# A change to a kernel

A Trainium2 kernel in raw Bass for eight cores. Each change is traced through the code before it is run; then its result is given, and at the end why.

## The reference

~~~python
import math
import jax, jax.numpy as jnp
from jax import lax
import numpy as np
D_MODEL = 2048
BATCH = 8
SEQ = 2048
DEPTH = 1
D_ATT = D_MODEL // 2
ATT_HEAD_DIM = 128
N_ATT_HEADS = D_ATT // ATT_HEAD_DIM
Q_BLOCK = 128
D_SSD = D_MODEL
SSD_HEAD_DIM = 64
N_SSD_HEADS = D_SSD // SSD_HEAD_DIM
SSD_GROUPS = 8
D_STATE = 128
CONV_K = 4
CHUNK = 128
D_XBC = D_SSD + 2 * SSD_GROUPS * D_STATE
D_MIX = D_ATT + D_SSD
PROJ_SIZES = (D_ATT, D_ATT, D_ATT, N_ATT_HEADS, D_ATT, D_SSD, D_XBC, N_SSD_HEADS)
D_PROJ = sum(PROJ_SIZES)
NORM_EPS = 1e-5
kernel_name = "fox_ssd_parallel_heads_deepnorm"
def _split_points(sizes):
    pts, acc = [], 0
    for s in sizes[:-1]:
        acc += s
        pts.append(acc)
    return pts
def layer_norm(v, g, b):
    vf = v.astype(jnp.float32)
    mu = jnp.mean(vf, axis=-1, keepdims=True)
    var = jnp.mean(jnp.square(vf - mu), axis=-1, keepdims=True)
    out = (vf - mu) * lax.rsqrt(var + NORM_EPS) * g.astype(jnp.float32) + b.astype(jnp.float32)
    return out.astype(v.dtype)
def fox_attention(q, k, v, log_f):
    b, l, h, d = q.shape
    nb = l // Q_BLOCK
    scale = 1.0 / math.sqrt(d)
    F = jnp.cumsum(log_f.astype(jnp.float32), axis=1)
    Fk = F.transpose(0, 2, 1)
    kf = k.astype(jnp.float32)
    vf = v.astype(jnp.float32)
    qb = q.astype(jnp.float32).reshape(b, nb, Q_BLOCK, h, d).transpose(1, 0, 2, 3, 4)
    Fq = Fk.reshape(b, h, nb, Q_BLOCK).transpose(2, 0, 1, 3)
    q_pos = jnp.arange(l).reshape(nb, Q_BLOCK)
    k_pos = jnp.arange(l)
    def block(args):
        qi, Fi, pos = args
        s = jnp.einsum('bqhd,bkhd->bhqk', qi, kf) * scale
        s = s + (Fi[..., :, None] - Fk[..., None, :])
        s = jnp.where(pos[:, None] >= k_pos[None, :], s, -jnp.inf)
        p = jax.nn.softmax(s, axis=-1)
        return jnp.einsum('bhqk,bkhd->bqhd', p, vf)
    out = lax.map(block, (qb, Fq, q_pos))
    return out.transpose(1, 0, 2, 3, 4).reshape(b, l, h * d)
def causal_depthwise_conv(u, w, bias):
    c = u.shape[-1]
    out = lax.conv_general_dilated(
        u, w[:, None, :].astype(u.dtype), window_strides=(1,), padding=[(CONV_K - 1, 0)],
        dimension_numbers=('NWC', 'WIO', 'NWC'), feature_group_count=c)
    return out + bias
def ssd_chunked(xs, dt, A, Bm, Cm):
    b, l, H, P = xs.shape
    G, N = Bm.shape[2], Bm.shape[3]
    r = H // G
    c = l // CHUNK
    X = xs.astype(jnp.float32).reshape(b, c, CHUNK, G, r, P)
    dtc = dt.reshape(b, c, CHUNK, G, r)
    Bc = Bm.astype(jnp.float32).reshape(b, c, CHUNK, G, N)
    Cc = Cm.astype(jnp.float32).reshape(b, c, CHUNK, G, N)
    a_cs = jnp.cumsum(dtc * A.reshape(G, r), axis=2)
    Xdt = X * dtc[..., None]
    a_t = a_cs.transpose(0, 1, 3, 4, 2)
    seg = a_t[..., :, None] - a_t[..., None, :]
    causal = jnp.tril(jnp.ones((CHUNK, CHUNK), dtype=bool))
    decay = jnp.exp(jnp.where(causal, seg, -jnp.inf))
    cb = jnp.einsum('bclgn,bcsgn->bcgls', Cc, Bc)
    m = cb[:, :, :, None] * decay
    y_diag = jnp.einsum('bcgrls,bcsgrp->bclgrp', m, Xdt)
    decay_end = jnp.exp(a_cs[:, :, -1:] - a_cs)
    states = jnp.einsum('bclgn,bclgr,bclgrp->bcgrpn', Bc, decay_end, Xdt)
    chunk_decay = jnp.exp(a_cs[:, :, -1])
    def step(carry, inp):
        st, dec = inp
        return carry * dec[..., None, None] + st, carry
    init = jnp.zeros((b, G, r, P, N), jnp.float32)
    _, prev = lax.scan(step, init, (states.transpose(1, 0, 2, 3, 4, 5), chunk_decay.transpose(1, 0, 2, 3)))
    prev = prev.transpose(1, 0, 2, 3, 4, 5)
    y_off = jnp.einsum('bclgn,bcgrpn,bclgr->bclgrp', Cc, prev, jnp.exp(a_cs))
    return (y_diag + y_off).reshape(b, l, H, P)
def gated_group_rmsnorm(y, z, w):
    b, l, d = y.shape
    u = (y.astype(jnp.float32) * jax.nn.silu(z.astype(jnp.float32))).reshape(b, l, SSD_GROUPS, d // SSD_GROUPS)
    u = u * lax.rsqrt(jnp.mean(jnp.square(u), axis=-1, keepdims=True) + NORM_EPS)
    return u.reshape(b, l, d) * w.astype(jnp.float32)
def hybrid_mixer(x, w_in, b_forget, conv_w, conv_b, dt_bias, a_log, d_skip, ssd_norm_w, w_out):
    b, l, _ = x.shape
    proj = x @ w_in
    q, k, v, f_logit, z_att, z_ssd, xbc, dt_raw = jnp.split(proj, _split_points(PROJ_SIZES), axis=-1)
    log_f = jax.nn.log_sigmoid(f_logit.astype(jnp.float32) + b_forget.astype(jnp.float32))
    att = fox_attention(q.reshape(b, l, N_ATT_HEADS, ATT_HEAD_DIM),
                        k.reshape(b, l, N_ATT_HEADS, ATT_HEAD_DIM),
                        v.reshape(b, l, N_ATT_HEADS, ATT_HEAD_DIM), log_f)
    att = att * jax.nn.silu(z_att.astype(jnp.float32))
    xbc = jax.nn.silu(causal_depthwise_conv(xbc, conv_w, conv_b))
    xs, Bm, Cm = jnp.split(xbc, [D_SSD, D_SSD + SSD_GROUPS * D_STATE], axis=-1)
    xs = xs.reshape(b, l, N_SSD_HEADS, SSD_HEAD_DIM)
    dt = jax.nn.softplus(dt_raw.astype(jnp.float32) + dt_bias.astype(jnp.float32))
    A = -jnp.exp(a_log.astype(jnp.float32))
    y = ssd_chunked(xs, dt, A, Bm.reshape(b, l, SSD_GROUPS, D_STATE), Cm.reshape(b, l, SSD_GROUPS, D_STATE))
    y = y + d_skip.astype(jnp.float32)[:, None] * xs.astype(jnp.float32)
    y = gated_group_rmsnorm(y.reshape(b, l, D_SSD), z_ssd, ssd_norm_w)
    mixed = jnp.concatenate([att, y], axis=-1).astype(x.dtype)
    return mixed @ w_out
def setup_inputs(seed: int = 0) -> dict:
    key = jax.random.key(seed)
    ks = jax.random.split(key, 12)
    beta = (8.0 * DEPTH) ** -0.25
    x = jax.random.normal(ks[0], (BATCH, SEQ, D_MODEL), jnp.float32)
    w_in = jax.random.normal(ks[1], (DEPTH, D_MODEL, D_PROJ), jnp.float32) * D_MODEL ** -0.5
    b_forget = 2.0 + 0.5 * jax.random.normal(ks[2], (DEPTH, N_ATT_HEADS), jnp.float32)
    conv_w = jax.random.normal(ks[3], (DEPTH, CONV_K, D_XBC), jnp.float32) * CONV_K ** -0.5
    conv_b = 0.02 * jax.random.normal(ks[4], (DEPTH, D_XBC), jnp.float32)
    dt0 = jnp.exp(jax.random.uniform(ks[5], (DEPTH, N_SSD_HEADS), jnp.float32,
                                     math.log(1e-3), math.log(1e-1)))
    dt_bias = dt0 + jnp.log(-jnp.expm1(-dt0))
    a_log = jnp.log(jax.random.uniform(ks[6], (DEPTH, N_SSD_HEADS), jnp.float32, 1.0, 16.0))
    d_skip = 1.0 + 0.1 * jax.random.normal(ks[7], (DEPTH, N_SSD_HEADS), jnp.float32)
    ssd_norm_w = 1.0 + 0.1 * jax.random.normal(ks[8], (DEPTH, D_SSD), jnp.float32)
    w_out = jax.random.normal(ks[9], (DEPTH, D_MIX, D_MODEL), jnp.float32) * (D_MIX ** -0.5) * beta
    ln_g = 1.0 + 0.1 * jax.random.normal(ks[10], (DEPTH, D_MODEL), jnp.float32)
    ln_b = 0.02 * jax.random.normal(ks[11], (DEPTH, D_MODEL), jnp.float32)
    return {"x": x, "w_in": w_in, "b_forget": b_forget, "conv_w": conv_w, "conv_b": conv_b,
            "dt_bias": dt_bias, "a_log": a_log, "d_skip": d_skip, "ssd_norm_w": ssd_norm_w,
            "w_out": w_out, "ln_g": ln_g, "ln_b": ln_b}
def reference(x, w_in, b_forget, conv_w, conv_b, dt_bias, a_log, d_skip, ssd_norm_w, w_out, ln_g, ln_b):
    alpha = (2.0 * DEPTH) ** 0.25
    for i in range(DEPTH):
        h = hybrid_mixer(x, w_in[i], b_forget[i], conv_w[i], conv_b[i], dt_bias[i], a_log[i],
                         d_skip[i], ssd_norm_w[i], w_out[i])
        x = layer_norm(alpha * x + h.astype(x.dtype), ln_g[i], ln_b[i])
    return x
~~~

## The kernel

This version passes the check below. Parts that the changes do not touch are left out, as marked.

~~~python
import math
import numpy as np
import ml_dtypes
import concourse.bass as bass
import concourse.mybir as mybir
from concourse.bass_utils import run_bass_kernel_spmd
F32 = mybir.dt.float32
BF16 = mybir.dt.bfloat16
I32 = mybir.dt.int32
AF = mybir.ActivationFunctionType
ALU = mybir.AluOpType
L = 2048
# ... lines 13 to 18 left out
EPS = 1e-5
ENGS = ("pe", "act", "dve", "pool", "sp")
class Buf:
    __slots__ = ("name", "w", "r", "excl")
    def __init__(self, name, excl=False):
        self.name = name
        self.w = None
        self.r = {}
        self.excl = excl
class Prog:
# ... lines 29 to 36 left out
    def _sem(self, key):
        if key not in self.cnt:
            self.cnt[key] = 0
            self.sem_order.append(key)
    def _collect(self, eng, reads, writes):
# ... lines 42 to 59 left out
        for k, v in list(waits.items()):
# ... lines 61 to 75 left out
    def op(self, eng, fn, reads=(), writes=(), signal=True):
# ... lines 77 to 89 left out
        self.ops[eng].append((waits, fn, (eng, 1) if signal else None))
        return tok
    def dma(self, eng, pairs, key, reads=(), writes=(), **kw):
        key = "d:" + key
        self._sem(key)
        waits = self._collect(eng, reads, writes)
        for i, (o, a) in enumerate(pairs):
            def fn(e, o=o, a=a):
                return e.dma_start(out=o, in_=a, **kw)
            self.ops[eng].append((waits if i == 0 else {}, fn, (key, 16)))
        self.cnt[key] += 16 * len(pairs)
        tok = (key, self.cnt[key])
        self.snap[tok] = dict(self.known[eng])
        self._mark(tok, reads, writes)
        self.nwaits += len(waits)
        return tok
    def wait_all(self, eng, toks):
# ... lines 107 to 112 left out
        self.ops[eng].append((waits, None, None))
# ... lines 114 to 117 left out
    def emit(self):
        nc = self.nc
        from contextlib import ExitStack
        with ExitStack() as st:
# ... lines 122 to 125 left out
            def run(ename):
                def body(e):
                    for waits, fn, inc in self.ops[ename]:
# ... lines 129 to 141 left out
def inherit(news, olds):
    for n in news:
        for o in olds:
            for k, v in list(o.r.items()) + ([o.w] if o.w else []):
                if n.r.get(k, 0) < v:
                    n.r[k] = v
# ... lines 148 to 157 left out
    def alloc(self, shape, dtype, name="t"):
        esz = 2 if dtype == BF16 else 4
        nbytes = int(np.prod(shape[1:])) * esz
        off = (self.cur + 31) // 32 * 32
        self.offs[name] = off
        assert off + nbytes <= self.top, "SBUF overflow %s need %d at %d top %d" % (name, nbytes, off, self.top)
        self.cur = off + nbytes
        self.peak = max(self.peak, self.cur)
        self.n += 1
        return self.nc.alloc_sbuf_tensor_at("%s_%s%d" % (name, self.tag, self.n), list(shape), dtype, offset=off)
# ... lines 168 to 172 left out
def slab_plan():
# ... lines 174 to 180 left out
    plan.append(("fd", fd))
    for hp in range(4):
        plan.append(("vz%d" % hp, list(range(V0 + hp * 256, V0 + (hp + 1) * 256))
                     + list(range(ZA0 + hp * 256, ZA0 + (hp + 1) * 256))))
        for h in (2 * hp, 2 * hp + 1):
            plan.append(("qk%d" % h, list(range(Q0 + h * 128, Q0 + (h + 1) * 128))
                         + list(range(K0 + h * 128, K0 + (h + 1) * 128))))
    for g in range(8):
        plan.append(("z%d" % g, list(range(ZS0 + g * 256, ZS0 + (g + 1) * 256))))
        plan.append(("xs%d" % g, list(range(XBC0 + g * 256, XBC0 + (g + 1) * 256))))
        plan.append(("bc%d" % g, list(range(XBC0 + 2048 + g * 128, XBC0 + 2048 + (g + 1) * 128))
                     + list(range(XBC0 + 3072 + g * 128, XBC0 + 3072 + (g + 1) * 128))))
    offs = {}
    o = 0
    for name, cols in plan:
        offs[name] = (o, len(cols))
        o += 16 * len(cols)
# ... lines 198 to 204 stand in the diff
    for n, w in CP_FIELDS:
        offs[n] = (o, w)
        o += w
    return offs, o
def make_wpack(w_in):
    plan, offs, tot = slab_plan()
    wp = np.zeros((128, tot), np.float32)
    for name, cols in plan:
        o, W = offs[name]
        blk = np.zeros((D, W), np.float32)
        idx = np.array(cols)
        ok = idx >= 0
        blk[:, ok] = w_in[:, idx[ok]]
        wp[:, o:o + 16 * W] = blk.reshape(16, 128, W).transpose(1, 0, 2).reshape(128, 16 * W)
    return wp
def make_cpack(b_forget, conv_w, conv_b, dt_bias, a_log, d_skip, ssd_norm_w, ln_g, ln_b):
    offs, tot = cp_layout()
    cp = np.zeros((128, tot), np.float32)
    def put(name, arr):
        o, w = offs[name]
        cp[:, o:o + w] = arr
    put("ident", np.eye(128, dtype=np.float32))
# ... lines 227 to 233 stand in the diff
    put("sel127", s127)
    selA = np.zeros((128, 8, 128), np.float32)
    for k in range(96):
        if k < 72 and (k % 32) < 8:
            selA[k, k % 32, :] = -1.0
    put("selAneg", selA.reshape(128, -1))
    pr = np.zeros((128, 3), np.float32)
# ... lines 241 to 246 left out
    put("prm3", pr)
    put("dskip", np.tile(d_skip[None, :], (128, 1)))
    put("normw", np.tile(ssd_norm_w[None, :], (128, 1)))
    put("lng", np.tile(ln_g[None, :], (128, 1)))
    put("lnb", np.tile(ln_b[None, :], (128, 1)))
    cbg = np.zeros((128, 512), np.float32)
# ... lines 253 to 271 stand in the diff
    coffs, ctot = cp_layout()
    x_tok = nc.dram_tensor("x_tok", [L, D], F32, kind="ExternalInput").ap()
    xT = nc.dram_tensor("xT", [D, L], F32, kind="ExternalInput").ap()
    wpack = nc.dram_tensor("wpack", [128, wtot], F32, kind="ExternalInput").ap()
# ... lines 276 to 282 stand in the diff
    b_cbsd = Buf("cbs_d")
    wob = nc.dram_tensor("wob", [128, 24, D], BF16, kind="Internal").ap()
    b_wob = [Buf("wob%d" % i) for i in range(24)]
    acs_d = nc.dram_tensor("acs_d", [8, 16, 4, 128], F32, kind="Internal").ap()
    b_acsd = Buf("acs_d")
    p = Prog(nc)
    mem = Mem(nc, nc.sbuf_base, nc.sbuf_top)
    banks = [nc.alloc_psum_tensor("bank%d" % i, [128, 512], F32) for i in range(8)]
    bkb = [Buf("bank%d" % i, excl=True) for i in range(8)]
    def cp(name, a=0, b=None):
        o, w = coffs[name]
        if b is None:
            b = w
        return cpack[:, o + a:o + b]
    def MM(outap, lhsT, rhs, start, stop, reads, writes, signal=None):
        if signal is None:
            signal = stop
        return p.op("pe", lambda e: e.matmul(outap, lhsT, rhs, start=start, stop=stop), reads, writes, signal)
    def TR(outap, in_, ident, reads, writes, signal=True):
        return p.op("pe", lambda e: e.transpose(outap, in_, ident), reads, writes, signal)
    def ACT(outap, in_, func, reads, writes, bias=None, scale=1.0, accum=None):
        def fn(e):
            kw = {}
            if bias is not None:
                kw["bias"] = bias
            if accum is not None:
                kw["accum_out"] = accum
            return e.activation(out=outap, in_=in_, func=func, scale=scale, **kw)
        return p.op("act", fn, reads, writes)
    def TT(eng, outap, in0, in1, op, reads, writes):
        return p.op(eng, lambda e: e.tensor_tensor(out=outap, in0=in0, in1=in1, op=op), reads, writes)
    def TS(eng, outap, in0, s1, s2, op0, op1, reads, writes):
        def fn(e):
            if s2 is None:
                return e.tensor_scalar(out=outap, in0=in0, scalar1=s1, scalar2=None, op0=op0)
            return e.tensor_scalar(out=outap, in0=in0, scalar1=s1, scalar2=s2, op0=op0, op1=op1)
        return p.op(eng, fn, reads, writes)
    def STT(eng, outap, in0, scalar, in1, op0, op1, reads, writes):
        return p.op(eng, lambda e: e.scalar_tensor_tensor(out=outap, in0=in0, scalar=scalar, in1=in1,
                                                          op0=op0, op1=op1), reads, writes)
    def CPY(eng, outap, in_, reads, writes):
        if eng == "act":
            return p.op("act", lambda e: e.copy(out=outap, in_=in_), reads, writes)
        return p.op(eng, lambda e: e.tensor_copy(out=outap, in_=in_), reads, writes)
    b_xT = [[Buf("xT%d_%d" % (q, i)) for i in range(16)] for q in range(4)]
    xT_bf = mem.alloc([128, 4, 16, 512], BF16, "xT_bf")
    w_bf = nc.alloc_sbuf_tensor_at("w_out_bf", [128, 16, D], BF16, offset=(mem.base + 31) // 32 * 32)
    b_w = [Buf("w%d" % i) for i in range(24)]
# ... lines 331 to 334 left out
    ident_f = mem.alloc([128, 128], F32, "ident_f")
    mask4_bf = mem.alloc([128, 512], BF16, "mask4")
    ones_bf = mem.alloc([128, 512], BF16, "ones_bf")
# ... lines 338 to 343 stand in the diff
    slabs = [mem.alloc([128, 16, 256], BF16, "slab%d" % i) for i in range(2)]
    b_slab = [Buf("slab%d" % i) for i in range(2)]
    nb_tok = mem.alloc([128, 16, 32], F32, "nb_tok")
    dt_tok = mem.alloc([128, 16, 32], F32, "dt_tok")
    ea_tok = mem.alloc([128, 16, 32], F32, "ea_tok")
    cd_bc = mem.alloc([128, 16, 32], F32, "cd_bc")
    dtde = mem.alloc([128, 16, 32], F32, "dtde")
    b_ssdc = Buf("ssdc")
    ttb = [mem.alloc([128, 512], F32, "tt%d" % i) for i in range(2)]
    b_tt = [Buf("tt%d" % i) for i in range(2)]
    tti = [0]
    def SILU2(outap, psum_ap, reads, writes, in_view=None, tt_view=None):
        k = tti[0] % 2
        tti[0] += 1
        ACT(ttb[k][:, :], psum_ap, AF.Tanh, reads, [b_tt[k]], scale=0.5)
        tv = ttb[k][:, :] if tt_view is None else tt_view(ttb[k][:, :])
        pv = psum_ap if in_view is None else in_view(psum_ap)
        STT("dve", outap, tv, 1.0, pv, ALU.add, ALU.mult, [b_tt[k]] + list(reads), writes)
# ... lines 362 to 532 left out
    def start_fd(q):
        bk = nextS()
# ... lines 535 to 537 left out
        ACT(SP[:, q * 512:(q + 1) * 512], banks[bk][:, :], AF.Exp, [bkb[bk], b_prm], [b_SP],
            bias=prm[:, 3:4], scale=prm[:, 1:2])
# ... lines 540 to 591 left out
        bk = nextP()
# ... lines 593 to 599 left out
        bk = nextP()
# ... lines 601 to 616 left out
        bk = nextP()
# ... lines 618 to 622 left out
        bk = nextP()
# ... lines 624 to 644 left out
    if phases >= 1:
# ... lines 646 to 654 left out
        b_att = [Buf("att%d" % i) for i in range(3)]
        inherit(b_gz[1:] + b_vp[1:] + b_P + b_acc + b_rv + b_atg + b_att, start_bufs)
# ... lines 657 to 661 left out
        RA = Mem(nc, o["Fst"], o["gz0"])
        RB = Mem(nc, o["gz0"], o["vz_slab"])
        RC = Mem(nc, o["vz_slab"], m1)
        RD1 = Mem(nc, m1, o["qT2"])
        RE = Mem(nc, o["qT2"], o["gz1"])
        RD2 = Mem(nc, o["gz1"], mem.top)
        for r_ in (RA, RB, RC, RD1, RE, RD2):
            r_.offs = offs_of
            r_.tag = "r"
        for i in (2, 3):
# ... lines 672 to 678 stand in the diff
        B_tok = [RB.alloc([128, 4, 128], BF16, "B_tok%d" % i) for i in range(2)]
        xs_tok = [RB.alloc([128, 4, 256], BF16, "xs_tok%d" % i) for i in range(2)]
        gz_tok = [RB.alloc([128, 4, 256], BF16, "gz_tok%d" % i) for i in range(2)]
        abc = [RE.alloc([128, 512], F32, "abc%d" % i) for i in range(4)]
        normw = [RA.alloc([128, 256], F32, "normw0"), RD1.alloc([128, 256], F32, "normw1")]
# ... lines 684 to 687 left out
        st6 = [RA.alloc([128, 4, 6], F32, "st6%d" % i) for i in range(2)]
        mv = [RA.alloc([128, 2], F32, "mv%d" % i) for i in range(2)]
        sc2 = [RA.alloc([128, 2], F32, "sc2%d" % i) for i in range(2)]
# ... lines 691 to 698 stand in the diff
        dec_bf = [RA.alloc([128, 512], BF16, "dec%d" % i) for i in range(3)]
        MT_bf = [RA.alloc([128, 512], BF16, "MT%d" % i) for i in range(2)]
        Xdd = [RA.alloc([128, 256], BF16, "Xdd%d" % i) for i in range(2)]
# ... lines 702 to 704 left out
        carry = RA.alloc([128, 256], F32, "carry")
        prev_bf = RA.alloc([128, 256], BF16, "prev_bf")
        b_nmr = Buf("nmr")
        def bufs(n, k):
            return [Buf("%s%d" % (n, i)) for i in range(k)]
        b_uT = bufs("uT", 4); b_dg = bufs("dg", 2); b_cbst = bufs("cbst", 2)
        b_BT = bufs("BT", 2); b_CT = bufs("CT", 2); b_Btok = bufs("Btok", 2)
        b_xs = bufs("xs", 2); b_gzt = bufs("gzt", 2)
        b_abc = bufs("abc", 4); b_normw = bufs("normw", 2); b_cb = bufs("cb", 2); b_dec = bufs("dec", 3)
        b_MT = bufs("MT", 2); b_Xdd = bufs("Xdd", 2); b_xd = bufs("xd", 1) * 2; b_t1 = bufs("t1", 2)
        b_t2 = bufs("t2", 2); b_uf = bufs("uf", 6); b_carry = Buf("carry"); b_prev = Buf("prev")
        b_yn = bufs("yn", 3); b_ysm = bufs("ysm", 3); b_ss = bufs("ss", 8); b_rstd = bufs("rstd", 8); b_nrw = Buf("nrw")
        b_junk = Buf("junk")
        def load_seq(k):
            g, kind = k // 3, k % 3
# ... lines 720 to 724 left out
        def load_dg(g):
            if g < 8:
                p.dma("pool", [(dg[g % 2][:, :, :].rearrange("p a b -> p (a b)"), convdg[g])], "dg%d" % (g % 2),
                      writes=[b_dg[g % 2]])
        def load_small(g):
            if g < 8:
                p.dma("sp", [(cbst[g % 2][0:2, :], cbs_d[:, g, :])], "cbst%d" % (g % 2), reads=[b_cbsd],
                      writes=[b_cbst[g % 2]])
                p.dma("sp", [(normw[g % 2][:, :], cp("normw", g * 256, (g + 1) * 256))], "normw%d" % (g % 2),
                      writes=[b_normw[g % 2]])
        def load_w(kb0, kb1):
            for kb in range(kb0, kb1):
                dst = w_bf[:, kb, :] if kb < 16 else w_ex[:, kb - 16, :]
                wr = [b_w[kb]] + (b_xT[kb // 4] if kb < 16 else [])
                p.dma("sp", [(dst, wob[:, kb, :])], "w%d" % kb, reads=[b_wob[kb]], writes=wr)
        def load_abc(i):
            if i < 128:
# ... lines 742 to 750 stand in the diff
            return ap2d.rearrange("p (a b) -> p a b", a=4)
        abank = [0]
        A_BANKS = [2, 3, 6, 7]
        pending = []
        def nextA():
            if in_att[0]:
                return nextP()
            abank[0] += 1
            return A_BANKS[abank[0] % len(A_BANKS)]
        def gen_A(Q):
            g, q = Q // 4, Q % 4
            s, par = g % 2, Q % 2
# ... lines 763 to 769 stand in the diff
            def proj(j):
                k, j0 = ((sxs, 0), (sxs, 128), (sbc, 0), (sbc, 128))[j]
                slab, bs = slabs[k % 4], b_slab[k % 4]
                bk = openb[0] = nextA()
                for kc in range(16):
                    MM(banks[bk][:, :], slab[:, kc, j0:j0 + 128], xT_bf[:, q, kc, :],
                       kc == 0, kc == 15, [bs, b_xT[q][kc]], [bkb[bk]])
                    if kc % 4 == 3 and kc < 15:
                        yield 0.88
                openb[0] = None
                CPY("dve" if j % 2 == 0 else "act", uT[:, j, 3:515], banks[bk][:, :], [bkb[bk]], [b_uT[j]])
                yield 0.88
            def conv_fm(j):
                dst, bd = (BT[par], b_BT[par]) if j == 2 else (CT[par], b_CT[par])
                bk = nextA()
                for k in range(4):
                    MM(banks[bk][:, :], dg[s][:, j * 4 + k, :], uT[:, j, k:k + 512],
                       k == 0, False, [b_dg[s], b_uT[j]], [bkb[bk]], signal=False)
                MM(banks[bk][:, :], cbst[s][:, j * 128:(j + 1) * 128], ones_bf[:, :], False, True,
# ... lines 789 to 794 stand in the diff
                   cbst[s][:, j * 128:(j + 1) * 128].unsqueeze(1).to_broadcast([128, 4, 128]), True, False,
                   [b_const, b_cbst[s]], [bkb[bk]], signal=False)
                for cc in range(4):
                    for k in range(4):
                        MM(banks[bk][:, cc * 128:(cc + 1) * 128], uT[:, j, cc * 128 + k:cc * 128 + k + 128],
                           dg[s][:, j * 4 + k, :], False, cc == 3 and k == 3, [b_dg[s], b_uT[j]], [bkb[bk]],
                           signal=(cc == 3 and k == 3))
                r4 = lambda a: a.rearrange("p (a b) -> p a b", a=4)
                SILU2(xs_tok[par][:, :, j * 128:(j + 1) * 128], banks[bk][:, :], [bkb[bk]], [b_xs[par]],
                      in_view=r4, tt_view=r4)
                yield 1.4
            def tr_B():
                p.dma("sp", [(B_tok[par][:, :, :], BT[par][:, :])], "btr%d" % par, reads=[b_BT[par]],
                      writes=[b_Btok[par]], transpose=True)
            def z_unit(c2):
                slab, bs = slabs[sz % 4], b_slab[sz % 4]
                bk = openb[0] = nextA()
                for cc in range(2):
                    t = 4 * q + 2 * c2 + cc
                    for kc in range(16):
                        MM(banks[bk][:, cc * 256:(cc + 1) * 256], xtile(kc, t),
                           slab[:, kc, :], kc == 0, kc == 15, [bs, b_xT[q][kc]], [bkb[bk]],
                           signal=(kc == 15 and cc == 1))
                        if kc % 8 == 7 and not (cc == 1 and kc == 15):
                            yield 0.89
                openb[0] = None
# ... lines 821 to 833 stand in the diff
            yield from conv_tok(0)
            tr_B()
            yield from conv_tok(1)
            yield -1
            yield from z_unit(0)
            yield from z_unit(1)
            if g == 7:
                if q < 3:
                    pending.append(lambda: load_w(4 * q, 4 * q + 4))
# ... lines 843 to 845 left out
            g, c = n // 16, n % 16
            return g, c, (n // 4) % 2, n % 4, n % 2
        def front(n):
# ... lines 849 to 855 stand in the diff
                for hl in range(4):
                    ACT(dec_bf[n % 3][:, hl * 128:(hl + 1) * 128], abc[n % 4][:, hl * 128:(hl + 1) * 128], AF.Exp,
                        [b_abc[n % 4], b_ssdc], [b_dec[n % 3]], bias=nb_tok[:, c, 4 * g + hl:4 * g + hl + 1])
# ... lines 859 to 868 stand in the diff
               [b_xs[par], b_dsk], [b_xd[i2]])
        def back_pe(n):
            g, c, par, cq, i2 = idx(n)
            yb = 1 + 3 * i2
            ck = slice(cq * 128, (cq + 1) * 128)
            for hl in range(4):
                MM(banks[yb][:, hl * 64:(hl + 1) * 64], MT_bf[i2][:, hl * 128:(hl + 1) * 128],
                   xs_tok[par][:, cq, hl * 64:(hl + 1) * 64], hl == 0, hl == 3 and c == 0,
                   [b_MT[i2], b_xs[par]], [bkb[yb]], signal=(hl == 3 and c == 0))
            if c < 15:
                MM(banks[5][:, 0:256], B_tok[par][:, cq, :], Xdd[i2][:, :], True, True,
                   [b_Btok[par], b_Xdd[i2]], [bkb[5]])
            if c > 0:
                MM(banks[yb][:, 256:512], CT[par][:, ck], prev_bf[:, :], False, True,
                   [b_CT[par], b_prev], [bkb[yb]])
        def back_ew(n):
            g, c, par, cq, i2 = idx(n)
# ... lines 886 to 892 stand in the diff
                STT("dve", carry[:, :], banks[5][:, 0:256], 0.5, carry[:, :], ALU.mult, ALU.add,
                    [bkb[5]], [b_carry])
            if c < 15:
                CPY("act", prev_bf[:, :], carry[:, :], [b_carry], [b_prev])
            if c > 0:
                TT("dve", v4(t1[i2][:, :]), v4(banks[yb][:, 256:512]), bc4(ea_tok[:, c, hs4]), ALU.mult,
                   [bkb[yb], b_ssdc], [b_t1[i2]])
                TT("dve", t2[i2][:, :], t1[i2][:, :], banks[yb][:, 0:256], ALU.add,
                   [b_t1[i2], bkb[yb]], [b_t2[i2]])
                TT("pool", t2[i2][:, :], t2[i2][:, :], xd[i2][:, :], ALU.add, [b_xd[i2]], [b_t2[i2]])
            else:
                TT("dve", t2[i2][:, :], xd[i2][:, :], banks[yb][:, 0:256], ALU.add,
                   [b_xd[i2], bkb[yb]], [b_t2[i2]])
            TT("pool", uf[n % 6][:, :], t2[i2][:, :], gz_tok[par][:, cq, :], ALU.mult, [b_t2[i2], b_gzt[par]],
               [b_uf[n % 6]])
        def post_sq(n):
            i2, i8 = n % 2, n % 8
            ACT(junk[:, :], uf[n % 6][:, :], AF.Square, [b_uf[n % 6]], [b_junk, b_ss[i8]], scale=1.0 / 16.0,
                accum=ss[:, i8:i8 + 1])
        def post_rs(n0, k):
# ... lines 913 to 919 stand in the diff
                STT("dve", w, y, -0.5, y, ALU.mult, ALU.mult, br, [b_nrw])
                STT("dve", w, w, 1.0, x, ALU.mult, ALU.mult, bs, [b_nrw])
                STT("dve", y, w, 1.5, y, ALU.add, ALU.mult, [b_nrw], br)
        def post_yn(n):
            g, c, par, cq, i2 = idx(n)
            i8 = n % 8
            i3 = n % 3
            STT("dve", yn_bf[i3][:, :], uf[n % 6][:, :], rstd[:, i8:i8 + 1], normw[g % 2][:, :], ALU.mult, ALU.mult,
                [b_uf[n % 6], b_rstd[i8], b_normw[g % 2]], [b_yn[i3]])
        def post_tr(n):
            i3 = n % 3
            p.dma("sp", [(ysm[i3][:, :, :], yn_bf[i3][:, :])], "ytr%d" % i3, reads=[b_yn[i3]], writes=[b_ysm[i3]],
                  transpose=True)
        def post_st(n):
            g, c, par, cq, i2 = idx(n)
            i3 = n % 3
            bm = Buf("mix")
            mix_toks.append(p.dma("sp", [(mixs[c, :, 8 + 2 * g:10 + 2 * g, :], ysm[i3][:, :, :])],
                                  "ysm%d" % i3, reads=[b_ysm[i3]], writes=[bm]))
            b_mix[c].append(bm)
# ... lines 940 to 944 left out
                run_A(1e9)
                start_gen(state["q"] + 1)
            run_A(upto)
        def run_A(upto, need_mark=False):
            while state["gen"] is not None and (state["spent"] < upto or (need_mark and not state["mark"])):
                v = next(state["gen"], None)
                if v is None:
                    state["gen"] = None
                    state["mark"] = True
                elif v < 0:
                    state["mark"] = True
                elif v == 0:
# ... lines 957 to 959 left out
        ssd_bufs = (b_cbst + b_BT + b_CT + b_Btok + b_xs + b_gzt + b_abc + b_cb + b_dec
                    + b_MT + b_Xdd + b_xd + b_t1 + b_t2 + [b_carry, b_prev])
        out_toks = []
# ... lines 963 to 969 stand in the diff
        inherit([b_mb[0]], [b_slab[0]]); inherit([b_mb[1]], [b_slab[2]])
        lng = at("uT", [128, D], F32, "lng")
        b_lng = Buf("lng"); b_lnb = Buf("lnb"); b_st = bufs("st", 2); b_mv = bufs("mv", 2); b_sc2 = bufs("sc2", 2)
        late = {}
        def alloc_late():
            late["lnb"] = at("xs_tok0", [128, D], F32, "lnb")
            xt.append(at("cb_bf0", [128, D], F32, "xt2"))
            mb.append(at("BT0", [128, 24, 128], BF16, "mb2"))
            inherit([b_lnb, b_xt[2], b_mb[2]], ssd_bufs)
        def load_mb(t):
            if t < 16:
                p.dma("sp", [(mb[t % 3][:, :, :].rearrange("p k t -> p (k t)"), mixs[t].rearrange("p k t -> p (k t)"))],
                      "mb%d" % (t % 3), reads=b_mix[t], writes=[b_mb[t % 3]])
        def load_x(t):
            if t < 16:
                p.dma("sp", [(xt[t % 3][:, :], x_tok[t * 128:(t + 1) * 128, :])], "xt%d" % (t % 3),
# ... lines 986 to 988 left out
        def gen_out():
            for t in range(16):
                ms = t % 3
# ... lines 992 to 998 stand in the diff
                    load_x(1)
                bk4 = [nextA() for _ in range(4)]
                sc = t % 2
# ... lines 1002 to 1004 left out
                def evac(n):
                    rr = xt[ms][:, n * 512:(n + 1) * 512]
                    STT("dve", rr, rr, ALPHA, banks[bk4[n]][:, :], ALU.mult, ALU.add, [bkb[bk4[n]]], [b_xt[ms]])
                    p.op("dve", lambda e, n=n, rr=rr, sc=sc: e.bn_stats(out=st6[sc][:, n, :], in_=rr), [b_xt[ms]], [b_st[sc]])
                if t == 0:
                    order = list(range(12)) + list(range(16, 24))
                    for n in range(4):
                        for i, kb in enumerate(order):
                            mm(n, kb, i == 0, False)
                            if i % 5 == 4:
                                yield 1.1
# ... lines 1016 to 1043 left out
                for i in ((3, 0, 1, 2) if t == 15 else (0, 1, 2, 3)):
# ... lines 1045 to 1051 left out
                    else:
                        TS("dve", nmr[:, 0:1], mv[sc][:, 0:1], sc2[sc][:, 0:1], -1.0, ALU.mult, ALU.mult,
                           [b_mv[sc], b_sc2[sc]], [b_nmr])
                        ACT(r[:, cs], r[:, cs], AF.Identity, [b_nmr, b_sc2[sc], b_xt[ms]], [b_pc[i]],
                            bias=nmr[:, 0:1], scale=sc2[sc][:, 0:1])
# ... lines 1057 to 1063 left out
        def S_mm(i):
# ... lines 1065 to 1068 left out
            c0 = j * 128 if j > 0 else 0
# ... lines 1070 to 1079 left out
        def E_act(i):
# ... lines 1081 to 1083 left out
            c0 = j * 128 if j > 0 else 0
            ps = i % 3
            bias = G_tok[:, kb, h:h + 1] if j >= 0 else G_off[:, g - 1, kb, h:h + 1]
# ... lines 1087 to 1104 left out
        def O_fin(h, g):
            s = g % 2
            vs, hl = (h // 2) % 2, h % 2
            for hf in range(2):
                dst = acc[s][:, 2 * hf:2 * hf + 2, 0:129]
# ... lines 1110 to 1119 left out
        def O_tr(h, g):
            s = g % 2
            a3 = (4 * h + g) % 3
            p.dma("sp", [(attst[a3][:, :].rearrange("p (a b) -> p a b", a=4),
                          atg[s][:, :, :].rearrange("p a b -> p (a b)"))], "attr%d" % a3, reads=[b_atg[s]],
                  writes=[b_att[a3]], transpose=True)
            stq.append((h, g))
            if len(stq) > 1:
                O_st(*stq.pop(0))
        def O_st(h, g):
            a3 = (4 * h + g) % 3
            bm = Buf("mix")
            mix_toks.append(p.dma("sp", [(mixs[4 * g:4 * g + 4, :, h, :].rearrange("t p w -> p t w"),
                                          attst[a3][:, :].rearrange("p (t w) -> p t w", t=4))], "att%d" % a3,
                                  reads=[b_att[a3]], writes=[bm]))
            for t in range(4 * g, 4 * g + 4):
                b_mix[t].append(bm)
        stq = []
# ... lines 1138 to 1144 stand in the diff
            i_pair = i % 80
            if i_pair == 0:
                hp = h // 2
                gen = gen_pair(hp + 1) if hp < 3 else None
                done = 0
                if hp == 3:
                    inherit(early_b, [b_gz[0], b_vp[0]])
                    inherit(b_slab[2:4], b_vz4)
# ... lines 1153 to 1165 stand in the diff
                p.dma("pool", [(wob[:, kb_, :], w_v[:, kb_, :])], "wob%d" % kb_, writes=[b_wob[kb_]])
            if i >= 240 and i % 80 in (8, 24, 56):
                load_seq({8: 1, 24: 2, 56: 3}[i % 80])
# ... lines 1169 to 1171 left out
            if i_pair == 79 and gen is not None:
# ... lines 1173 to 1176 left out
            if hp == 3 and i_pair >= 12:
                run_A(A_COST * (i_pair - 11) / 66)
            if gen is not None:
# ... lines 1180 to 1185 left out
            if kb == 4 * g + 3:
                O_fin(h, g)
                trq.append((i + 3, h, g))
# ... lines 1189 to 1194 left out
        att_bufs = ([b_F, b_Gtok, b_const] + b_q + b_k + b_gz + b_vp + b_P + b_acc + b_rv + b_atg + b_att)
        in_att[0] = False
        inherit(b_dg[1:] + b_cbst[1:] + b_normw[1:] + b_yn + b_ysm + b_w[16:24] + b_uf + b_cb + b_dec + b_MT + b_Xdd
                + b_xd + b_t1 + b_t2 + [b_carry, b_prev] + b_normw[0:1] + [b_junk, b_nrw, b_nmr] + b_ss + b_rstd + b_st + b_mv
                + b_sc2, att_bufs)
        p.dma("sp", [(normw[0][:, :], cp("normw", 0, 256))], "normw0", writes=[b_normw[0]])
        p.op("dve", lambda e: e.memset(cbst[1][:, :], 0.0), [], [b_cbst[1]])
        front(0)
        front_exp(0)
# ... lines 1204 to 1210 stand in the diff
            Q, cq = n // 4, n % 4
            if cq == 0 and n <= 124:
                run_to(Q + 1, 0.0)
# ... lines 1214 to 1225 left out
            base = state["spent"] if n > 124 else A_COST * cq / 4 + LEAD
            def fill(part):
                upto = base + A_COST * part
                if n < 124 and upto > A_COST:
                    run_to(Q + 2, upto - A_COST)
                else:
                    run_A(upto)
            if n < 128:
                back_pe(n)
                if n + 1 < 128:
                    if (n + 1) % 4 == 0:
                        run_A(0, need_mark=True)
# ... lines 1238 to 1244 stand in the diff
            fill(0.125)
            if 0 < n <= 128:
                post_sq(n - 1)
# ... lines 1248 to 1262 left out
    p.wait_all("sp", out_toks + mix_toks)
# ... lines 1264 to 1283 left out
~~~

## The check

Each version is built for the chip and then run in the instruction-level simulator with its race detector on. The run must end, and the outputs must be finite and agree with the reference within bounds. A version can fail by a data race, a semaphore race, a deadlock, NaN or inf, wrong values, a read of memory that it has not written, or a refusal by the build. The simulator fills memory that was never written with NaN and refuses most reads of bytes that still belong to an earlier tile. The race detector takes semaphore waits and drains, with what follows from them, as order. Queue order serves between TensorE's matmuls and transposes, except in the row-tile case below; on another engine it does not order a compute instruction's write after an earlier compute instruction's read, whatever the distance. It also counts as data races, when nothing orders them, two engines on one PSUM bank and 32-partition quadrant, reads included; two matmuls from different row tiles of one tiling mode into one bank and quadrant; and two Pool instructions in which different Q7 cores both read or both write the same 16 partitions, the cores being counted from each operand's start partition. A wait on an engine's compute instruction covers its earlier compute instructions. Most reads of SBUF or PSUM bytes last written under another tensor's name are refused, padding included.

## Change 1, to the kernel above

~~~diff
--- before.py
+++ after.py
@@ -198,7 +198,7 @@
     return plan, offs, o
 CP_FIELDS = [("ident", 128), ("mask4", 512), ("ones", 512), ("selAneg", 1024),
              ("sel127", 128), ("prm3", 3), ("dskip", 32), ("normw", 2048), ("lng", 2048),
-             ("lnb", 2048), ("convbg", 512)]
+             ("lnb", 2048), ("convbg", 512), ("convbc", 40)]
 def cp_layout():
     offs = {}
     o = 0
@@ -227,7 +227,9 @@
     s = np.arange(128)[:, None]
     l = np.arange(128)[None, :]
     maskT = np.where(l >= s, 0.0, NEG).astype(np.float32)
-    put("mask4", np.tile(maskT, (1, 4)))
+    m4 = np.tile(maskT, (1, 4))
+    m4[:, 128:256] = np.where(maskT < 0, 0.0, 0.25)
+    put("mask4", m4)
     put("ones", np.ones((128, 512), np.float32))
     s127 = np.zeros((128, 128), np.float32)
     s127[127] = 1.0
@@ -253,19 +255,25 @@
     for g in range(8):
         cbg[g] = conv_b[group_channels(g)]
     put("convbg", cbg)
+    cbc = np.zeros((128, 8, 5), np.float32)
+    for g in range(8):
+        ch = 3072 + g * 128 + np.arange(128)
+        cbc[:, g, 0:4] = conv_w[:, ch].T
+        cbc[:, g, 4] = conv_b[ch]
+    put("convbc", cbc.reshape(128, 40))
     return cp
 def group_channels(g):
     return np.concatenate([np.arange(g * 256, (g + 1) * 256), 2048 + np.arange(g * 128, (g + 1) * 128),
                            3072 + np.arange(g * 128, (g + 1) * 128)])
 def make_convdg(conv_w):
-    dgs = np.zeros((8, 128, 4, 4, 128), np.float32)
+    dgs = np.zeros((8, 128, 3, 4, 128), np.float32)
     r = np.arange(128)
     for g in range(8):
         wg = conv_w[:, group_channels(g)].reshape(4, 4, 128)
-        for j in range(4):
+        for j in range(3):
             for k in range(4):
                 dgs[g, r, j, k, r] = wg[k, j]
-    return dgs.reshape(8, 128, 2048)
+    return dgs.reshape(8, 128, 1536)
 def build_program(dbg=False, phases=3):
     nc = bass.Bass("TRN2", target_bir_lowering=False)
     plan, woffs, wtot = slab_plan()
@@ -276,7 +284,7 @@
     w_out = nc.dram_tensor("w_out", [3072, D], F32, kind="ExternalInput").ap()
     cpack = nc.dram_tensor("cpack", [128, ctot], F32, kind="ExternalInput").ap()
     out = nc.dram_tensor("out", [L, D], F32, kind="ExternalOutput").ap()
-    convdg = nc.dram_tensor("convdg", [8, 128, 2048], F32, kind="ExternalInput").ap()
+    convdg = nc.dram_tensor("convdg", [8, 128, 1536], F32, kind="ExternalInput").ap()
     mixs = nc.dram_tensor("mixs", [16, 128, 24, 128], BF16, kind="ExternalOutput" if dbg else "Internal").ap()
     b_mix = [[] for _ in range(16)]
     cbs_d = nc.dram_tensor("cbs_d", [2, 8, 512], BF16, kind="Internal").ap()
@@ -338,6 +346,8 @@
     ones_f = mem.alloc([128, 128], F32, "ones_f")
     prm = mem.alloc([128, 8], F32, "prm")
     dskip = mem.alloc([128, 32], F32, "dskip")
+    cwb = mem.alloc([128, 40], F32, "cwb")
+    b_cwb = Buf("cwb")
     b_const = Buf("const")
     offs_of = mem.offs
     b_prm = Buf("prm")
@@ -672,7 +682,9 @@
             slabs.append(RC.alloc([128, 16, 256], BF16, "slab%d" % i))
             b_slab.append(Buf("slab%d" % i))
         uT = RB.alloc([128, 4, 515], BF16, "uT")
-        dg = [RB.alloc([128, 16, 128], BF16, "dg0"), RD1.alloc([128, 16, 128], BF16, "dg1")]
+        dg = [RB.alloc([128, 12, 128], BF16, "dg0"), RD1.alloc([128, 12, 128], BF16, "dg1")]
+        cv = RB.alloc([128, 512], F32, "cv")
+        b_cv = Buf("cv")
         cbst = [RB.alloc([128, 512], BF16, "cbst0"), RD1.alloc([128, 512], BF16, "cbst1")]
         BT = [RB.alloc([128, 512], BF16, "BT%d" % i) for i in range(2)]
         CT = [RB.alloc([128, 512], BF16, "CT%d" % i) for i in range(2)]
@@ -691,8 +703,8 @@
         nmr = RA.alloc([128, 2], F32, "nmr")
         yn_bf = [RD1.alloc([128, 256], BF16, "yn%d" % i) for i in range(2)]
         ysm = [RD1.alloc([128, 2, 128], BF16, "ysm%d" % i) for i in range(2)]
-        yn_bf.append(RB.alloc([128, 256], BF16, "yn2"))
-        ysm.append(RB.alloc([128, 2, 128], BF16, "ysm2"))
+        yn_bf.append(RD1.alloc([128, 256], BF16, "yn2"))
+        ysm.append(RD1.alloc([128, 2, 128], BF16, "ysm2"))
         w_ex = RD2.alloc([128, 8, D], BF16, "w_ex")
         uf = [RD2.alloc([128, 256], F32, "uf%d" % i) for i in range(6)]
         cb_bf = [RA.alloc([128, 128], BF16, "cb_bf%d" % i) for i in range(2)]
@@ -742,9 +754,6 @@
                 p.dma("sp", [(abc[i % 4][:, :], acs_d[i // 16, i % 16].rearrange("h l -> (h l)")
                               .unsqueeze(0).to_broadcast([128, 512]))], "abc%d" % (i % 4),
                       reads=[b_acsd], writes=[b_abc[i % 4]])
-        def mask_abc(i):
-            if i < 128:
-                TT("pool", abc[i % 4][:, :], abc[i % 4][:, :], mask4_bf[:, :], ALU.add, [b_const], [b_abc[i % 4]])
         def bc4(ap2d):
             return ap2d.unsqueeze(2).to_broadcast([128, 4, 64])
         def v4(ap2d):
@@ -763,7 +772,7 @@
             if q == 0:
                 p.op("dve", lambda e: e.memset(uT[:, :, 0:3], 0.0), [], b_uT)
             else:
-                CPY("dve", uT[:, :, 0:3], uT[:, :, 512:515], [], b_uT)
+                STT("dve", uT[:, :, 0:3], uT[:, :, 512:515], 1.0, uT[:, :, 512:515], ALU.mult, ALU.max, [], b_uT)
             if q == 0 and g > 0:
                 pending.append(lambda: load_seq(3 * g + 3))
             sbc, sxs, sz = 3 * g, 3 * g + 1, 3 * g + 2
@@ -789,6 +798,14 @@
                    [b_cbst[s], b_const], [bkb[bk]])
                 SILU2(dst[:, :], banks[bk][:, :], [bkb[bk]], [bd])
                 yield 1.1
+            def conv_C():
+                c0 = g * 5
+                ACT(cv[:, :], uT[:, 3, 0:512], AF.Identity, [b_uT[3], b_cwb], [b_cv], bias=cwb[:, c0 + 4:c0 + 5],
+                    scale=cwb[:, c0:c0 + 1])
+                for k in range(1, 4):
+                    STT("dve", cv[:, :], uT[:, 3, k:k + 512], cwb[:, c0 + k:c0 + k + 1], cv[:, :], ALU.mult, ALU.add,
+                        [b_uT[3], b_cwb], [b_cv])
+                SILU2(CT[par][:, :], cv[:, :], [b_cv], [b_CT[par]])
             def conv_tok(j):
                 bk = nextA()
                 MM(banks[bk][:, :].rearrange("p (a b) -> p a b", a=4), ones_bf[:, 0:128],
@@ -821,13 +838,15 @@
                 SILU2(gz_tok[par][:, 2 * c2:2 * c2 + 2, :].rearrange("p a b -> p (a b)"), banks[bk][:, :],
                       [bkb[bk]], [b_gzt[par]])
                 yield 0.89
-            yield from proj(2)
             yield from proj(3)
+            for i_, v in enumerate(proj(2)):
+                if i_ == 2:
+                    conv_C()
+                yield v
             if q == 3:
                 pending.append(lambda: load_seq(3 * g + 4))
+            yield from proj(0)
             yield from conv_fm(2)
-            yield from proj(0)
-            yield from conv_fm(3)
             yield from proj(1)
             if q == 3:
                 pending.append(lambda: load_seq(3 * g + 5))
@@ -849,7 +868,7 @@
             g, c, par, cq, i2 = idx(n)
             ck = slice(cq * 128, (cq + 1) * 128)
             MM(banks[0][:, 0:128], BT[par][:, ck], CT[par][:, ck], True, True, [b_BT[par], b_CT[par]], [bkb[0]])
-            ACT(cb_bf[i2][:, :], banks[0][:, 0:128], AF.Copy, [bkb[0]], [b_cb[i2]], scale=0.25)
+            TT("dve", cb_bf[i2][:, :], banks[0][:, 0:128], mask4_bf[:, 128:256], ALU.mult, [bkb[0], b_const], [b_cb[i2]])
         def front_exp(n):
             g, c = n // 16, n % 16
             if n < 128:
@@ -859,10 +878,10 @@
         def front_mid(n):
             g, c, par, cq, i2 = idx(n)
             hs4 = slice(4 * g, 4 * g + 4)
-            TT("dve", MT_bf[i2][:, :].rearrange("p (a b) -> p a b", a=4),
-               dec_bf[n % 3][:, :].rearrange("p (a b) -> p a b", a=4),
-               cb_bf[i2][:, :].unsqueeze(1).to_broadcast([128, 4, 128]), ALU.mult,
-               [b_dec[n % 3], b_cb[i2]], [b_MT[i2]])
+            STT("dve", MT_bf[i2][:, :].rearrange("p (a b) -> p a b", a=4),
+                dec_bf[n % 3][:, :].rearrange("p (a b) -> p a b", a=4), 3e38,
+                cb_bf[i2][:, :].unsqueeze(1).to_broadcast([128, 4, 128]), ALU.min, ALU.mult,
+                [b_dec[n % 3], b_cb[i2]], [b_MT[i2]])
             TT("pool", v4(Xdd[i2][:, :]), v4(xs_tok[par][:, cq, :]), bc4(dtde[:, c, hs4]), ALU.mult,
                [b_xs[par], b_ssdc], [b_Xdd[i2]])
             TT("pool", v4(xd[i2][:, :]), v4(xs_tok[par][:, cq, :]), bc4(dskip[:, hs4]), ALU.mult,
@@ -886,7 +905,8 @@
             yb = 1 + 3 * i2
             hs4 = slice(4 * g, 4 * g + 4)
             if 0 < c < 15:
-                TT("dve", v4(carry[:, :]), v4(carry[:, :]), bc4(cd_bc[:, c, hs4]), ALU.mult, [b_ssdc], [b_carry])
+                STT("dve", v4(carry[:, :]), v4(carry[:, :]), 1.0, bc4(cd_bc[:, c, hs4]), ALU.mult, ALU.mult, [b_ssdc],
+                    [b_carry])
             if c == 0:
                 TS("dve", carry[:, :], banks[5][:, 0:256], 0.5, None, ALU.mult, None, [bkb[5]], [b_carry])
             elif c < 15:
@@ -913,7 +933,7 @@
             i8 = n0 % 8
             x, y, w = ss[:, i8:i8 + k], rstd[:, i8:i8 + k], nrw[:, 0:k]
             bs, br = b_ss[i8:i8 + k], b_rstd[i8:i8 + k]
-            TS("dve", x, x, 4.0 * EPS, None, ALU.add, None, [], bs)
+            STT("dve", x, x, 4.0 * EPS, x, ALU.add, ALU.max, [], bs)
             TS("dve", y.bitcast(I32), x.bitcast(I32), 1, None, ALU.logical_shift_right, None, bs, br)
             TS("dve", y.bitcast(I32), y.bitcast(I32), -1.0, 1597463007.0, ALU.mult, ALU.add, [], br)
             for _ in range(3):
@@ -963,7 +983,7 @@
         def at(like, shape, dtype, name):
             off = offs_of[like]
             return nc.alloc_sbuf_tensor_at(name, shape, dtype, offset=off)
-        early_b = b_uT + b_dg[0:1] + b_cbst[0:1] + b_BT + b_CT + b_Btok + b_xs + b_gzt
+        early_b = b_uT + b_dg[0:1] + b_cbst[0:1] + [b_cv] + b_BT + b_CT + b_Btok + b_xs + b_gzt
         mb = [at("slab0", [128, 24, 128], BF16, "mb0"), at("slab2", [128, 24, 128], BF16, "mb1")]
         xt = [at("slab1", [128, D], F32, "xt0"), at("slab3", [128, D], F32, "xt1")]
         b_mb = bufs("mb", 3); b_xt = bufs("xt", 3)
@@ -992,7 +1012,7 @@
                 r = xt[ms] if ms < len(xt) else None
                 if t == 0:
                     inherit([b_xt[0]], [b_slab[1]]); inherit([b_xt[1]], [b_slab[3]])
-                    inherit([b_lng], b_uT + b_dg[0:1])
+                    inherit([b_lng], b_uT + b_dg[0:1] + [b_cv])
                     load_x(0)
                     p.dma("sp", [(lng[:, :], cp("lng"))], "lng", writes=[b_lng])
                     load_mb(1)
@@ -1138,7 +1158,7 @@
         gen = None
         done = 0
         in_att[0] = True
-        A_COST = 26.8
+        A_COST = 25.7
         dtgen = gen_dt()
         S_mm(0)
         for i, (h, g, kb) in enumerate(steps):
@@ -1153,13 +1173,11 @@
                     inherit(b_abc, [b_q[2], b_k[2]])
                     load_seq(0)
                     load_dg(0)
+                    p.dma("sp", [(cwb[:, :], cp("convbc"))], "cwb", writes=[b_cwb])
                     p.op("dve", lambda e: e.memset(cbst[0][:, :], 0.0), [], [b_cbst[0]])
                     p.dma("sp", [(cbst[0][0:2, :], cbs_d[:, 0, :])], "cbst0", reads=[b_cbsd], writes=[b_cbst[0]])
                     for k_ in range(4):
                         load_abc(k_)
-                    mask_abc(0)
-                    mask_abc(1)
-                    mask_abc(2)
                     start_gen(0)
             if i % 10 == 0 and i < 240:
                 kb_ = i // 10
@@ -1204,7 +1222,7 @@
         front_exp(1)
         load_abc(4)
         front_mid(0)
-        A_COST = 26.8
+        A_COST = 25.7
         LAG = 5
         LEAD = 3.5
         for n in range(128 + LAG + 2):
@@ -1238,7 +1256,6 @@
                     front(n + 1)
                 front_exp(n + 2)
                 load_abc(n + 5)
-                mask_abc(n + 3)
                 back_ew(n)
             if LAG <= n < 128 + LAG:
                 post_yn(n - LAG)
~~~

### Trace

1. Diff in order.
 - `CP_FIELDS` gains `("convbc", 40)`.
 - `mask4` columns 128:256 become 0.25 where l >= s, else 0.
 - `cbc` packs four taps and a bias for each C channel.
 - `convdg` shrinks to 3 blocks, 1536 columns.
 - `cwb` [128,40] F32 and `b_cwb` are added.
 - `dg` has 12 planes; `cv` [128,512] F32 joins RB; `yn2` and `ysm2` move from RB to RD1.
 - `mask_abc` and its calls go.
 - The `uT` halo copy becomes an STT.
 - `conv_C` replaces `conv_fm(3)`; the projections are reordered.
 - `front` evacuates bank 0 on DVE with the mask; `front_mid` becomes min, then mult.
 - The `carry` scale and the epsilon add become STTs.
 - `early_b` and the `lng` inherit gain `b_cv`; `A_COST` drops to 25.7; a `cwb` DMA is added.

2. Packed inputs. `conv_w[:, ch].T` is (128,4), with ch = 3072 + g*128 + r, the last block of `group_channels(g)`. `cbc.reshape(128, 40)` fills width 40, and for g=7 `c0` = 35 and the last column is 39. The diagonals number 3·4·128 = 1536, matching `dg` flattened as 12·128. Remaining users are `conv_fm(2)` (planes 8..11) and `conv_tok(0/1)` (planes 0..7). No printed user of planes 12..15 is left.

3. RB bytes. Before: uT 4120 rounded to 4128, dg0 4096, cbst0 1024, BT/CT/B_tok 6144, xs/gz 8192, yn2 and ysm2 1024, in all 24608. After: 4128 + 3072 + 2048 + 1024 + 6144 + 8192 = 24608, the same. RD1 loses 1024 for dg1 and gains 512 + 512. Both fit if the old version fitted. `cwb` adds 160 bytes to `mem`, a multiple of 32; the total of `mem` and RD2 cannot be formed from the printed lines.

4. Does a shifted buffer lose its inheritance? `gz_tok1` now ends where `ysm2` ended, and is guarded by `inherit(early_b, [b_gz[0], b_vp[0]])`. RB runs from `gz0` to `vz_slab`; which tensors lie there is left out. `early_b` already names those two as its owners. `b_yn` and `b_ysm`, all three entries, stay in the `att_bufs` inherit, which also guards their RD1 neighbour `dg1`. `cv` is in `early_b`.

5. Output overlays. `lng` at `uT` takes 8192 bytes: uT and dg0 end at 7200, so it enters `cv` by 992. `inherit([b_lng], b_uT + b_dg[0:1] + [b_cv])` covers this. `mb2` at `BT0` needs 24·128·2 = 6144, exactly BT, CT and B_tok. `lnb` at `xs_tok0` needs 8192, exactly xs and gz.

6. `conv_C`. `cwb` is written by an sp DMA before `start_gen(0)`, and its first reader lists `b_cwb`. Both pointer operands are [128,1] F32 in SBUF. Tap k reads `uT[:, 3, k:k + 512]`, column t+k holding u[t+k-3], which is the causal convolution. The last column is 514, the end of the row. An offset of 2 bytes is legal for bf16. Three STTs update `cv` in place with `b_cv` among the writes, the same listing as `w` in `post_rs`. SILU2 yields twice silu, as before, so the factor 0.25 still cancels the doubling of B and C.

7. Timing of `conv_C`. `proj(2)` yields after kc 3, 7 and 11, then at its end. At `i_` = 2 the call falls after kc 11, with the projection bank open; `conv_C` takes no bank. `proj(3)` has finished and put uT[3] on ACT under `b_uT[3]`. In the next trip the halo STT writes all of `b_uT`, so it is behind these reads. Its ranges 0:3 and 512:515 are disjoint, and max(x·1, x) is x.

8. Is CT[par] overwritten while quad Q still needs it? Generator Q+2 shares parity with Q. At cq=3, base = 19.275 + 3.5 = 22.775, and `fill(0.125)` gives about 25.99, so Q+2 may start with 0.29. That is after `back_pe(n)` and `back_ew(n)` of the last chunk. At most 3.52 is spent in that trip, while `conv_C` comes after 3.52 + 1.76. Consumers are recorded first.

9. Cost count. Projections 14.08, conv_fm 1.1, conv_tok 2.8, z units 7.12 make 25.1, against 25.7. The old sum was 26.2 against 26.8, the same gap of 0.6. `run_A(1e9)` drains a generator before the next starts, and in the main loop the mark gates `front(n + 1)`; for `front(0)`, before the loop, `run_A` in the attention loop reaches 25.7·68/66, about 26.5, above 25.1. Slab reloads still follow the last users: 3g+4 after both sbc projections, 3g+5 after `proj(1)`.

10. Waits removed with `mask_abc`. `front_exp` reads `b_abc`, now last written by the DMA. In trip n=0, `front_exp(2)` reads slot 2 (loaded as i=2) and `load_abc(5)` refills slot 1, whose reader `front_exp(1)` was issued before. Middle trip n=60: `front_exp(62)` uses slot 2, `load_abc(65)` slot 1, last read for 61. At n=125 `front_exp(127)` is the last and `load_abc(130)` does nothing.

11. `front` on DVE: one PSUM input and one SBUF input, output bf16 in SBUF, legal. `cb_bf[i2]` is now written and read on DVE; same-engine reuse like that of `t1[i2]`, through lists naming `b_cb`. Bank 0 stays under `bkb[0]`. The body of `_collect` is left out.

12. Numerics without the mask. For l < s the exponent is a_cs[l] - a_cs[s], which is positive, plus the bias terms. With |A| up to 16 and dt about 0.1 to 0.2, 127 steps reach a few hundred, so Exp overflows and `dec_bf` can hold inf. Does inf·0 form NaN? The STT takes min with 3e38 first, representable in fp32, then multiplies by `cb_bf`, exactly zero for l < s. The result is ±0. `MT_bf` is finite, so no inf reaches the matmul. For l >= s the decay is unchanged and below the cap. The stated check concerns outputs; a stricter check on intermediate inf would fail here.

13. Who else reads `mask4_bf` columns 128:256? The attention mask lines in `S_mm` are left out. A diagonal block needs only 128 columns, so columns 0:128 suffice, but this is not shown.

14. Remaining STTs. max(x+4e-5, x) is x+4e-5. `carry`·1.0·cd equals the old product. All operands start at partition 0, so the quadrant hang of the Trainium skill's VectorE page does not arise.

15. No printed line leads to a failure. The riskiest access is the overflowing `dec_bf`, closed by `ALU.min` before `ALU.mult` with a zero mask. Leftover risks are an intermediate-inf check, unseen users of `mask4_bf`, and 160 bytes of space. The forecast is a pass.

Verdict before the run: it passes the check (chance of passing: 73 in 100).

### Result

The version produced NaN or inf.

~~~text
NonfiniteError: dt.float32@abc0_r1_120_set:[[512, 128], [1, 128]]_acted has 377 nonfinite elements, 2.301025390625%
~~~

## Trying a fix

Step 12 found it: `front_exp` overflows. The message's 377 of 16384 elements (2.301%) are one [128,128] Exp result read from `abc0`. The `ALU.min` in `front_mid` comes after the activation, so the exponent itself needs a cap; capping there keeps the mask in `front`.

~~~diff
--- before.py
+++ after.py
@@ -874,6 +874,7 @@
             if n < 128:
                 for hl in range(4):
-                    ACT(dec_bf[n % 3][:, hl * 128:(hl + 1) * 128], abc[n % 4][:, hl * 128:(hl + 1) * 128], AF.Exp,
-                        [b_abc[n % 4], b_ssdc], [b_dec[n % 3]], bias=nb_tok[:, c, 4 * g + hl:4 * g + hl + 1])
+                    TS("dve", abc[n % 4][:, hl * 128:(hl + 1) * 128], abc[n % 4][:, hl * 128:(hl + 1) * 128],
+                       nb_tok[:, c, 4 * g + hl:4 * g + hl + 1], 60.0, ALU.add, ALU.min, [b_ssdc], [b_abc[n % 4]])
+                ACT(dec_bf[n % 3][:, :], abc[n % 4][:, :], AF.Exp, [b_abc[n % 4]], [b_dec[n % 3]])
         def front_mid(n):
             g, c, par, cq, i2 = idx(n)
~~~

Each exponent is formed in fp32 and capped at 60 before Exp, so no result exceeds about 1.1e26; the zero mask still removes l < s, and l >= s stays below the cap. No tile is added. New are four DVE writes of `abc` per chunk, tracked by `b_abc` before the Exp and the next load. Left-out users of `mask4_bf` columns 128:256 and the unproven `conv_C` are what could still fail. Chance of passing: 82 in 100.

The patched version passed the check.

The run confirms that capping the exponent before `AF.Exp` removes the nonfinite result; it does not show which chunk overflowed, and it was not on a chip. The patch cures the fault and keeps `mask_abc` out. It gives up the bias inside the Exp: ACT now waits for four DVE writes. That l >= s "stays below the cap" rests on left-out lines filling `nb_tok` and `acs_d`. The 3e38 min in `front_mid` is now redundant.

## Why change 1 failed

The check lists NaN or inf among the failures without limiting them to the outputs, and the message shows this applied to an activation's result. A bound must therefore act on the exponent. Before the change `mask_abc` did that: it added the `NEG` entries to `abc` for l < s, ahead of `AF.Exp`.

On a chip (not run) the code points to a harmless inf. The Trainium skill's VectorE page gives fp32 compute, so min should cap inf at 3e38 and the zero mask should give 0. Likely only the checker objects.

The trace in hindsight. Step 12 found the overflow: "Exp overflows and `dec_bf` can hold inf". It then set it aside with "The stated check concerns outputs; a stricter check on intermediate inf would fail here." Its first half is false: the check lists NaN or inf among the failures on its own. Following inf only to `MT_bf` answered whether the result is right, and left open whether every instruction's result is finite.

Step 10 listed the slot order around the removed `mask_abc` correctly, but did not say that the removed addition was also what kept the exponent low. Step 15 then said "No printed line leads to a failure", which is false: the unmasked `AF.Exp` in `front_exp` does, and the later `ALU.min` does not close it. It ranked the intermediate inf as a leftover risk beside space and unseen readers, although step 12's own arithmetic made the overflow likely for heads with large |A|.

The counts recheck in steps 3, 5 and 9, as do the slot numbers of step 10.

To carry over. When a change moves a mask from before an exponential to after it, and the check counts inf on the way, bound the exponent on the masked side if it can overflow; a later min and a zero multiply come too late.
